# A change to a kernel

A Trainium2 kernel in Tile. Each change is traced through the code before it is run; then its result is given, and at the end why.

## The inputs

From the reference program:

~~~python
D_MODEL = 1024
BATCH = 1
SEQ = 512
DEPTH = 1
D_MIX = D_MODEL
D_S5 = D_MIX // 2
S5_GROUP = 16
N_S5_GROUPS = D_S5 // S5_GROUP
S5_STATE = 64
D_GDN = D_MIX - D_S5
GDN_HEAD_DIM = 128
N_GDN_HEADS = D_GDN // GDN_HEAD_DIM
CONV_WIDTH = 4
CHUNK = 64
D_IN = D_S5 + 4 * D_GDN + 2 * N_GDN_HEADS
N_EXPERT_GROUPS = 4
EXPERTS_PER_GROUP = 8
N_EXPERTS = N_EXPERT_GROUPS * EXPERTS_PER_GROUP
TOP_K_IN_GROUP = 2
D_EXPERT = D_MODEL // 4
N_MOD = 6
EPS = 1e-6
DEPTH_2 = 2
N_META = 16
BLOCK = 128
PAD = BLOCK - N_META
D_RNN = D_MODEL
LRU_BLOCKS = 8
LRU_BS = D_RNN // LRU_BLOCKS
LRU_C = 8.0
CONV_A = 4
N_Q_HEADS = 16
N_KV_HEADS = 2
HEAD_DIM = 64
Q_PER_KV = N_Q_HEADS // N_KV_HEADS
WINDOW = 128
Q_DIM = N_Q_HEADS * HEAD_DIM
KV_DIM = N_KV_HEADS * HEAD_DIM
EVEN_IN = 2 * D_RNN + Q_DIM + 2 * KV_DIM
EVEN_MIX = D_RNN + Q_DIM
D_SSM = 2 * D_MODEL
SSD_HEADDIM = 64
SSD_HEADS = D_SSM // SSD_HEADDIM
SSD_GROUPS = 8
SSD_HPG = SSD_HEADS // SSD_GROUPS
SSD_STATE = 128
CONV_C = 4
def setup_inputs(seed=0):
    out = dict(first_inputs(seed))
    for name, value in second_inputs(seed + 1).items():
        if name != "x":
            out[name + "_2"] = value
    return out
def setup_inputs(seed=0):
    import zlib
    import numpy as np
    out = dict(_drawn_inputs(seed))
    spreads = {}
    factors = {'norm1_g': 3.403,
     'lam_re': 64.0,
     'log_step': 101.464,
     's5_b_re': 158.568,
     's5_b_im': 150.832,
     's5_c_re': 167.456,
     's5_c_im': 157.536,
     'w_glu': 2.837,
     'b_glu': 64.0,
     'gdn_norm_g': 3.889,
     'l0_lru_b_a_2': 33.578,
     'l0_lru_b_x_2': 8.0,
     'l0_ffn_conv_b_2': 5.375,
     'l1_ssm_conv_b_2': 7.726,
     'l1_ffn_conv_b_2': 8.0,
     'norm2_g': 6.214,
     'lam_im': 35.304}
    for name, (base, spread) in spreads.items():
        noise = np.random.default_rng([zlib.crc32(name.encode()), seed]).standard_normal(out[name].shape)
        drawn = base * np.exp(spread * noise) if base else spread * noise
        out[name] = jnp.asarray(drawn.astype(out[name].dtype))
    for name, factor in factors.items():
        out[name] = (out[name] * factor).astype(out[name].dtype)
    return out
~~~

## The kernel

This version passes the check below. Parts that the changes do not touch are left out, as marked.

~~~python
from contextlib import ExitStack, contextmanager
import concourse.bass as bass
import concourse.tile as tile
from concourse import mybir
F32 = mybir.dt.float32
F32R = mybir.dt.float32r
BF16 = mybir.dt.bfloat16
I32 = mybir.dt.int32
U32 = mybir.dt.uint32
AF = mybir.ActivationFunctionType
ALU = mybir.AluOpType
AX = mybir.AxisListType
PSUM = bass.MemoryType.PSUM
DRAM = bass.MemoryType.DRAM
EPS = 1e-6
D = 1024
T1 = 512
T2 = 528
NMETA = 16
UNIT = 1024
def f32(ap):
    return ap.bitcast(F32)
class Stream:
    def __init__(self, kb, ra=4, sa=2):
        self.kb, self.ra, self.sa = kb, ra, sa
        self.units = []
# ... lines 27 to 32 stand in the diff
        name, ap, split, width = self.units[self.nd]
        n = ap.shape[-1] if len(ap.shape) == 2 else ap.shape[-1] * ap.shape[-2]
        t = self.kb.wp.tile([128, UNIT], F32, tag="raw", bufs=self.kb.braw, name=f"raw{self.nd}")
        dst = t[:, :n]
        if len(ap.shape) == 3:
            dst = dst.rearrange("p (a b) -> p a b", a=ap.shape[1])
        self.kb.nc.sync.dma_start(dst, ap)
        self.raw[self.nd] = (t, n)
        self.nd += 1
    def _split(self):
        i = self.ns
        name, ap, split, width = self.units[i]
        t, n = self.raw.pop(i)
        nc = self.kb.nc
        if split:
            hi = self.kb.wp.tile([128, UNIT], F32R, tag="whi", bufs=self.kb.bw, name=f"whi{i}")
# ... lines 49 to 55 stand in the diff
        self.ns += 1
    def ensure(self, i):
        last = len(self.units) - 1
        while self.nd <= min(i + self.ra, last):
            self._load()
        if self.stop is not None:
            last = min(last, self.stop - 1)
        while self.ns <= min(i + self.sa, last):
            self._split()
    def take(self, name):
# ... lines 66 to 69 left out
        return self.parts.pop(i)
class PE:
    def __init__(self, tc):
        self.tc, self.fixed, self.last = tc, False, None
    def _add(self, ins):
        if self.fixed:
            if self.last is not None:
# ... lines 77 to 85 left out
    def transpose(self, *a, **k):
        return self._add(self.tc.nc.tensor.transpose(*a, **k))
class KB:
    def __init__(self, tc, ctx, args):
# ... lines 90 to 92 left out
        self.wp = ctx.enter_context(tc.tile_pool(name="wp", bufs=1))
        self.cp = ctx.enter_context(tc.tile_pool(name="cp", bufs=1))
        self.sp = ctx.enter_context(tc.tile_pool(name="sp", bufs=1))
# ... lines 96 to 120 left out
    def ps(self, tag="acc"):
        return self.pp.tile([128, self.nb, 512], F32, tag=tag, bufs=self.nps[tag], name=self.name("ps"))
    def aux(self):
        return self.ps("aux")
    def bank(self, tag):
        return self.pp.tile([128, 512], F32, tag=tag, bufs=self.nps[tag], name=self.name("pb"))
    def sb(self, shape, dt, tag, bufs):
        return self.sp.tile(shape, dt, tag=tag, bufs=bufs, name=self.name(tag))
    def phase(self, name):
        return self.tc.tile_pool(name=name, bufs=1, reuse_waits="tile")
    def x8(self, dt=F32):
        return self.sb([128, 8, T2], dt, "x8", 4)[:, :, :self.T]
    def row(self, pool, tag, bufs, dt=F32):
        return pool.tile([128, self.T], dt, tag=tag, bufs=bufs, name=self.name(tag))
    def consts(self, vecs, cst):
# ... lines 136 to 140 left out
        self.ident = self.C("ident")
# ... lines 142 to 155 left out
    def mm_step(self, ps, w, xh, xl, j, k, first, last):
        mm = self.pe.matmul
        hi, lo, m = w
        wh, wl = hi[:, j * m:(j + 1) * m], lo[:, j * m:(j + 1) * m]
# ... lines 160 to 165 left out
    def gemm(self, xh, xl, jobs, group=2, fine=False):
        i = 0
        while i < len(jobs):
# ... lines 169 to 198 left out
    def square_into(self, acc, src, first, eng=None):
        nc = self.nc
        if first:
            nc.scalar.activation(acc, src, AF.Square)
            return
        t = self.sb([128, self.T], F32, "sq", 2)
        if len(acc.shape) == 3:
            t = self.hv(t)
        nc.scalar.activation(t, src, AF.Square)
        (eng or nc.vector).tensor_tensor(acc, acc, t, op=ALU.add)
    def rstd(self, acc, n, eps=EPS):
        return self.bcast(*self.rstd_cols(acc, n, eps))
    def rstd_cols(self, acc, n, eps=EPS):
        nc = self.nc
        T = self.T
        starts = list(range(0, T - 127, 128))
        if T % 128:
            starts.append(T - 128)
        m = len(starts)
        ps = self.aux()
        for c, s in enumerate(starts):
            self.pe.matmul(ps[:, 0, c:c + 1], acc[:, s:s + 128], self.C("ones1"), start=True, stop=True)
        ms = self.sb([128, 8], F32, "ms", 2)
        nc.vector.tensor_scalar(ms[:, :m], ps[:, 0, :m], 1.0 / n, eps, op0=ALU.mult, op1=ALU.add)
        return self.rsqrt(ms[:, :m], m), starts
    def rsqrt(self, ms, m):
        nc = self.nc
        r0 = self.sb([128, 32], F32, "r0", 2)[:, :m]
        t = self.sb([128, 32], F32, "r1", 2)[:, :m]
        r = self.sb([128, 32], F32, "r2", 2)[:, :m]
# ... lines 229 to 234 left out
    def bcast(self, r, starts):
        nc = self.nc
        ps = self.aux()
        done = 0
        for c, s in enumerate(starts):
            e = s + 128
            while done < e:
                hi = done // self.H[0][1]
                off = done - hi * self.H[0][1]
                n = min(e - done, self.H[0][1] - off)
                self.pe.matmul(ps[:, hi, off:off + n], r[:, c:c + 1].to_broadcast([128, 128]),
                                 self.ident[:, done - s:done - s + n], start=True, stop=True)
                done += n
        return ps
    def residual(self, y, rps, h, gpre):
        nc = self.nc
        xh, xl = self.x8(F32R), self.x8(F32R)
        acc = self.sb([128, self.T], F32, "acc", 2)
# ... lines 253 to 257 left out
    def prenorm_chunk(self, h, k, gpre, xh, xl, acc):
        nc = self.nc
        g = gpre(k)
        nc.scalar.activation(xh[:, k], h[:, k], AF.Copy, scale=g)
        nc.vector.scalar_tensor_tensor(xl[:, k], h[:, k], g, f32(xh[:, k]), op0=ALU.mult, op1=ALU.subtract)
        self.square_into(acc, h[:, k], k == 0, nc.gpsimd)
    def rstd_sb(self, acc, n):
        rp = self.rstd(acc, n)
        r = self.sb([128, self.T], F32, "rstd", 1)
        self.nc.scalar.activation(self.hv(r), self.pv(rp), AF.Copy)
# ... lines 268 to 282 left out
def ffn(kb, pool, lay, xh, xl, acc, state):
# ... lines 284 to 288 left out
    def conv_in(q, ps):
        x = kb.row(pool, "fx", 2)
        nc.vector.tensor_tensor(kb.hv(x), kb.pv(ps), kb.hv(box["r"]), op=ALU.mult)
        a = kb.row(pool, "fa", 3)
# ... lines 293 to 298 left out
        def f(ps):
            if "r" not in box:
                box["r"] = kb.rstd_sb(acc, D)
            a = conv_in(c, ps)
            nc.scalar.activation(a, a, AF.Gelu_apprx_tanh)
            gcur[c] = a
        return f
    def evac_u(c):
        def f(ps):
            a = conv_in(22 + c, ps)
            g = gcur.pop(c)
            nc.vector.tensor_tensor(a, a, g, op=ALU.mult)
            ah[c] = kb.row(pool, "ah", 12, F32R)
            al[c] = kb.row(pool, "al", 12, F32R)
            nc.scalar.activation(ah[c], a, AF.Copy)
            nc.vector.tensor_tensor(al[c], a, f32(ah[c]), op=ALU.subtract)
# ... lines 315 to 319 left out
    yacc = kb.sb([128, T], F32, "acc", 2)
    kb.psum(3, 1)
    def evac_d(hf, m):
        def f(ps):
            y = box["y"]
            if hf == 0:
                nc.scalar.activation(kb.hv(y[:, m]), kb.pv(ps), AF.Copy)
                return
            nc.vector.tensor_tensor(kb.hv(y[:, m]), kb.pv(ps), kb.hv(y[:, m]), op=ALU.add)
            kb.square_into(yacc, y[:, m], m == 0)
            nc.scalar.activation(y[:, m], y[:, m], AF.Copy, scale=kb.V(f"{lay}_ffn_post_norm", m))
# ... lines 331 to 333 left out
    y = box["y"] = kb.x8()
# ... lines 335 to 355 left out
def exp_small(kb, out, x, n, r, i):
    ts, tt, stt = kb.nc.vector.tensor_scalar, kb.nc.vector.tensor_tensor, kb.nc.vector.scalar_tensor_tensor
    ts(r, x, 88.0, -87.3, op0=ALU.min, op1=ALU.max)
    ts(n, r, 1.4426950408889634, MAGIC, op0=ALU.mult, op1=ALU.add)
    ts(n, n, MAGIC, None, op0=ALU.subtract)
# ... lines 361 to 365 left out
        tt(out, out, r, op=ALU.mult)
# ... lines 367 to 370 left out
    tt(out, out, i.bitcast(F32), op=ALU.mult)
    ts(n, x, -87.3, None, op0=ALU.is_ge)
    tt(out, out, n, op=ALU.mult)
GELU_C = 0.7978845608028654
def gelu2(kb, out, x, t):
    nc = kb.nc
    nc.scalar.activation(t, x, AF.Square)
# ... lines 378 to 402 left out
def l0_mixer(kb, pool, xh, xl, acc, state):
# ... lines 404 to 407 left out
    def lru(dt=F32):
        return kb.row(pool, "lru", 14, dt)
    def pt(shape, tag, bufs, dt=F32):
        return pool.tile(shape, dt, tag=tag, bufs=bufs, name=kb.name(tag))
# ... lines 412 to 436 left out
        def f(ps):
            if j % 4 == 0:
                load_wax(j // 4)
            x = kb.row(pool, "tx", 2)
            scaled(ps, x)
            c = kb.row(pool, "tc", 2)
            cw = lambda t: kb.V("l0_lru_conv_w", t * 8 + j)
            nc.scalar.activation(c, x, AF.Identity, bias=kb.V("l0_lru_conv_b", j), scale=cw(3))
            for s in (1, 2, 3):
                nc.vector.scalar_tensor_tensor(c[:, s:], x[:, :-s], cw(3 - s), c[:, s:], op0=ALU.mult, op1=ALU.add)
            if j % 2 == 0:
                R2[j // 2] = pt([128, 2, T], "S", 3)
            r = R2[j // 2][:, j % 2]
            mn = kb.row(pool, "tm", 1)
            U[j] = lru()
            for w, b in ((0, "l0_lru_b_a"), (1, "l0_lru_b_x")):
                for t0, n in kb.H:
                    p = kb.bank("g")[:, :n]
                    t = slice(t0, t0 + n)
                    nc.tensor.matmul(p, wax[w][:, 128 * (j % 4):128 * (j % 4) + 128], c[:, t], start=True, stop=True)
                    if w == 0:
                        nc.scalar.activation(mn[:, t], p, AF.Relu, bias=nb[:, j:j + 1], scale=-1.0)
                        nc.scalar.activation(r[:, t], p, AF.Abs, bias=kb.V(b, j))
                    else:
                        nc.scalar.activation(U[j][:, t], p, AF.Tanh, bias=hb[:, j:j + 1], scale=0.5)
            nc.scalar.activation(r, r, AF.Tanh, scale=0.5)
            nc.scalar.activation(mn, mn, AF.Exp, scale=-1.0)
            nc.vector.scalar_tensor_tensor(r, r, 1.0, mn, op0=ALU.add, op1=ALU.mult)
            nc.vector.scalar_tensor_tensor(U[j], U[j], 1.0, c, op0=ALU.add, op1=ALU.mult)
        return f
    def recurrence(js):
        A = {}
        R = R2[js[0] // 2]
# ... lines 470 to 477 left out
        nc.scalar.activation(R, R, AF.Sqrt, scale=0.25)
# ... lines 479 to 487 left out
        nc.vector.tensor_tensor(lo, src, f32(hi), op=ALU.subtract)
# ... lines 489 to 498 left out
        def f(ps):
            x = kb.row(pool, "tx", 2)
            scaled(ps, x)
            hilo(qh[:, j], ql[:, j], x)
# ... lines 503 to 512 left out
        ps = [kb.bank("t") for _ in range(2)]
# ... lines 514 to 536 left out
        ps = kb.bank("t").rearrange("p (a b) -> p a b", a=2)
# ... lines 538 to 548 left out
    def attention_block(i):
        t0, n = QB[i]
        lo = max(NMETA, t0 - 128)
# ... lines 552 to 564 left out
        ps = kb.bank("t")
# ... lines 566 to 572 left out
    def softmax(blk, kv, j0):
        t0, n, nk, kk, kc, ch, vh, vl, dist = blk
        S = pt([128, 4, 248], "S", 3)
# ... lines 576 to 615 left out
    def attention():
        todo = None
        for i in range(len(QB)):
            blk = attention_block(i)
            for kv in range(2):
                for j0 in (0, 4):
                    S = softmax(blk, kv, j0)
                    if todo:
                        values(*todo)
                    todo = (blk, kv, j0, S)
# ... lines 626 to 629 left out
        def f(ps):
            x, q = kb.row(pool, "tx", 2), kb.row(pool, "tc", 2)
            scaled(ps, x)
            gelu2(kb, x, x, q)
            nc.vector.scalar_tensor_tensor(U[j], x, 0.5, U[j], op0=ALU.mult, op1=ALU.mult)
        return f
    kb.psum(2, 1, g=2)
# ... lines 637 to 642 left out
    kb.psum(2, 0, s=2, t=2)
    attention_meta()
    yacc = kb.sb([128, T], F32, "acc", 2)
    y = {}
    def evac_oa(m):
        def f(ps):
            y[m] = lru()
            nc.scalar.activation(kb.hv(y[m]), kb.pv(ps), AF.Copy)
        return f
    def evac_ob(m):
        def f(ps):
            nc.vector.tensor_tensor(kb.hv(y[m]), kb.pv(ps), kb.hv(y[m]), op=ALU.add)
            kb.square_into(yacc, y[m], m == 0)
            nc.scalar.activation(y[m], y[m], AF.Copy, scale=kb.V("l0_mix_post_norm", m))
# ... lines 657 to 689 left out
def l1_mixer(kb, pool, dram, xh, xl, acc, state):
    nc = kb.nc
    kb.psum(2, 1, s=2)
    T = kb.T
    box = {}
    def pt(shape, tag, bufs, dt=F32):
        return pool.tile(shape, dt, tag=tag, bufs=bufs, name=kb.name(tag))
    def row():
        return kb.row(pool, "row", 12)
    def scaled(ps, dst, m=128):
# ... lines 700 to 712 left out
        d, t1, t2, t3, sp, cs = r
# ... lines 714 to 724 left out
        nc.vector.tensor_tensor(t2, t2, sp, op=ALU.mult)
# ... lines 726 to 735 left out
    R = {}
    def evac_conv(key, q):
        def f(ps):
            x = kb.row(pool, "tx", 2)
            scaled(ps, x)
            c = row()
            cw = lambda t: kb.V("l1_ssm_conv_w", t * 32 + q)
            nc.scalar.activation(c, x, AF.Identity, bias=kb.V("l1_ssm_conv_b", q), scale=cw(3))
            for s in (1, 2, 3):
                nc.vector.scalar_tensor_tensor(c[:, s:], x[:, :-s], cw(3 - s), c[:, s:], op0=ALU.mult, op1=ALU.add)
            nc.scalar.activation(c, c, AF.Silu)
            R[key] = c
        return f
    def evac_z(q):
        def f(ps):
            c = row()
            scaled(ps, c)
            nc.scalar.activation(c, c, AF.Silu)
            R["z", q] = c
# ... lines 755 to 786 left out
    Y = [kb.x8() for _ in range(2)]
    def ssd(g):
        B, C = R.pop(("B", g)), R.pop(("C", g))
        xs = [R.pop(("x", 2 * g + i)) for i in range(2)]
        ps = kb.bank("s").rearrange("p (c n) -> p c n", c=4)
# ... lines 792 to 797 left out
        ps = kb.aux().rearrange("p a b -> p (a b)")[:, 84:84 + T]
# ... lines 799 to 814 left out
        nc.vector.tensor_tensor(v(xw[:, 0]), v(p0[:, :256]), cols_[:, 1, 0, h4, None].to_broadcast([128, 4, 64]),
                                op=ALU.mult)
        for i in range(2):
            p1 = kb.bank("s").rearrange("p (c n) -> p c n", c=4)
            for c in range(1, 5):
                t0, n = CK[c]
                nc.tensor.transpose(p1[:n, c - 1], xs[i][:, t0:t0 + n], kb.ident)
# ... lines 822 to 824 left out
            nc.vector.tensor_tensor(v4(xd[:L1, 1:, f]), v4(p1[:L1]),
                                    cols_[:L1, 0, 1:, h2, None].to_broadcast([L1, 4, 2, 64]), op=ALU.mult)
            nc.vector.tensor_tensor(v4(xw[:L1, 1:, f]), v4(p1[:L1, :3]),
                                    cols_[:L1, 1, 1:4, h2, None].to_broadcast([L1, 3, 2, 64]), op=ALU.mult)
        pv = pt([128, 4, 256], "pv", 1)
        cd = P.pop(("cd", g))
        for c2 in range(2):
            ps = kb.bank("s")
            for c in (2 * c2, 2 * c2 + 1):
# ... lines 834 to 836 left out
                if c == 0:
                    nc.scalar.activation(pv[:, 0], st, AF.Copy)
                    continue
                nc.vector.tensor_tensor(v(pv[:, c]), v(pv[:, c - 1]), cd[:, :, c - 1:c].to_broadcast([128, 4, 64]),
                                        op=ALU.mult)
                nc.vector.tensor_tensor(pv[:, c], st, pv[:, c], op=ALU.add)
        gacc = kb.sb([128, T], F32, "acc", 2)
        ys = []
        for i in range(2):
            d = P.pop(("d", g, i))
            for n, w in ((L0, slice(0, L0)), (L1, slice(L0, T))):
                nc.vector.tensor_tensor(d[:n, :, w], d[:n, :, w],
                                        cbm[:n, None, w].to_broadcast([n, 2, w.stop - w.start]), op=ALU.mult)
# ... lines 850 to 860 left out
            t, e = kb.row(pool, "ty", 2), P.pop(("e", g, i))
            y = Y[g // 4][:, q % 8]
            ys.append(y)
# ... lines 864 to 866 left out
            nc.vector.tensor_tensor(y, y, R.pop(("z", q)), op=ALU.mult)
# ... lines 868 to 878 left out
    yacc = kb.sb([128, T], F32, "acc", 2)
    y = {}
    def split(u, hi, lo):
        for k in range(8):
            q = 8 * u + k
            g = kb.V("l1_gate_norm", q)
            src = Y[u][:, k]
            nc.scalar.activation(hi(k), src, AF.Copy, scale=g)
            nc.vector.scalar_tensor_tensor(lo(k), src, g, f32(hi(k)), op0=ALU.mult, op1=ALU.subtract)
    def evac_o(u, m):
        def f(ps):
            if u == 0:
                y[m] = row()
                nc.scalar.activation(kb.hv(y[m]), kb.pv(ps), AF.Copy)
                return
            nc.vector.tensor_tensor(kb.hv(y[m]), kb.pv(ps), kb.hv(y[m]), op=ALU.add)
            kb.square_into(yacc, y[m], m == 0)
            nc.scalar.activation(y[m], y[m], AF.Copy, scale=kb.V("l1_mix_post_norm", m))
        return f
    for u in range(2):
        hi8 = kb.x8(F32R)
        if u == 0:
            lo8 = kb.x8(F32R)
            lo = lambda k, t=lo8: t[:, k]
        else:
            two = [pt([128, 2, T], tag, n, F32R) for tag, n in (("dec", 3), ("dec", 3), ("dec", 3), ("bc", 2))]
            lo = lambda k: two[k // 2][:, k % 2]
        hi = lambda k, t=hi8: t[:, k]
        split(u, hi, lo)
        yield from kb.gemm(hi, lo, [([(f"l1o{u}{m}", 8)], evac_o(u, m)) for m in range(8)], group=1)
# ... lines 909 to 911 left out
def ada_plan(S, a, b, k):
    for hf in range(2):
        S.plan(f"ada{b}{k}{hf}", a["w_ada"][b, k, hf], split=False)
class Ada:
    def __init__(self, kb, cs, mod):
        self.kb, self.cs, self.mod = kb, cs, mod
        self.ps = None
    def step(self, b, k):
        kb, nc = self.kb, self.kb.nc
# ... lines 921 to 928 left out
    def finish(self, b):
        kb, nc, ps = self.kb, self.kb.nc, self.ps
        rows = kb.sb([128, 512], F32, "acc", 2)
        nc.gpsimd.memset(rows, 0.0)
        for r in range(4):
# ... lines 934 to 936 left out
            else:
                nc.scalar.activation(rows[s], ps[s], AF.Copy)
        pt = kb.bank("ada")
        for i in range(4):
            kb.pe.transpose(pt[:, 128 * i:128 * i + 128], rows[:, 128 * i:128 * i + 128], kb.ident)
# ... lines 942 to 945 left out
def modulated(kb, xs, k, s, sh, xh, xl, dst):
    nc = kb.nc
    nc.vector.tensor_scalar(dst, xs, s, sh, op0=ALU.mult, op1=ALU.add)
    nc.scalar.activation(xh[:, k], dst, AF.Copy)
    nc.vector.tensor_tensor(xl[:, k], dst, f32(xh[:, k]), op=ALU.subtract)
class S5:
    def __init__(self, kb, pool, dram, big, tab):
        self.kb, self.pool, self.dram, self.nc = kb, pool, dram, kb.nc
# ... lines 954 to 957 left out
    def pt(self, shape, tag, bufs, dt=F32):
        return self.pool.tile(shape, dt, tag=tag, bufs=bufs, name=self.kb.name(tag))
    def cmul(self, o, a, b, t):
        tt = self.nc.vector.tensor_tensor
        tt(t[0], a[0], b[0], op=ALU.mult)
        tt(t[1], a[1], b[1], op=ALU.mult)
        tt(o[0], t[0], t[1], op=ALU.subtract)
        tt(t[0], a[0], b[1], op=ALU.mult)
        tt(t[1], a[1], b[0], op=ALU.mult)
        tt(o[1], t[0], t[1], op=ALU.add)
    def params(self):
        kb, nc, pt = self.kb, self.nc, self.pt
# ... lines 970 to 977 left out
        tt, ts, stt = nc.vector.tensor_tensor, nc.vector.tensor_scalar, nc.vector.scalar_tensor_tensor
        ei = pt([128, 32], "s5i", 1, I32)
        exp_small(kb, st, ls, t0, t1, ei)
        tt(ar, lr, st, op=ALU.mult)
        tt(ai, li, st, op=ALU.mult)
        exp_small(kb, mag, ar, t0, t1, ei)
        tt(rho, mag, mag, op=ALU.mult)
        tt(rho, rho, rho, op=ALU.mult)
        tt(rho, rho, rho, op=ALU.mult)
        import math
        ts(n, ai, 1.0 / (2 * math.pi), MAGIC, op0=ALU.mult, op1=ALU.add)
        ts(n, n, MAGIC, None, op0=ALU.subtract)
        c1 = 6.28125
        c2 = math.floor((2 * math.pi - c1) * 2 ** 20) / 2 ** 20
        c3 = 2 * math.pi - c1 - c2
        for cc in (c1, c2, c3):
# ... lines 994 to 997 left out
        tt(t0, t0, t0, op=ALU.mult)
# ... lines 999 to 1005 left out
        for k in (1, 2, 4):
            tmp = [big[i][:, :32 * k].rearrange("p (j g) -> p j g", g=32) for i in range(2)]
            bc = lambda ap: ap[:, None].to_broadcast([128, k, 32])
            self.cmul((P[:, 0, 8 - 2 * k:8 - k], P[:, 1, 8 - 2 * k:8 - k]), (P[:, 0, 8 - k:8], P[:, 1, 8 - k:8]),
                      (bc(P[:, 0, 8 - k]), bc(P[:, 1, 8 - k])), tmp)
        tt(t0, lr, lr, op=ALU.mult)
        tt(t1, li, li, op=ALU.mult)
        tt(t0, t0, t1, op=ALU.add)
# ... lines 1014 to 1019 left out
        for k in (1, 2, 4):
            tmp = [big[i][:, :32 * k].rearrange("p (j g) -> p j g", g=32) for i in range(2)]
            bc = lambda ap: ap[:, None].to_broadcast([128, k, 32])
# ... lines 1023 to 1040 left out
        while k < 64:
            tmp = [big[i][:, :32 * k].rearrange("p (g j) -> p g j", g=32) for i in range(2)]
            bc = lambda ap: ap[:, :, None].to_broadcast([128, 32, k])
# ... lines 1044 to 1047 left out
        sg = kb.c1("sgn")
# ... lines 1049 to 1062 left out
        tt(self.Dm, v[:, :, None].to_broadcast([16, 32, 16]),
           kb.ident[:16, None, :16].to_broadcast([16, 32, 16]), op=ALU.mult)
    def matrices(self, e):
        kb, nc, pt = self.kb, self.nc, self.pt
# ... lines 1067 to 1069 left out
        tt = nc.vector.tensor_tensor
        def build(dst, tmp, f, n, i0, i1):
            bf = lambda x: x[:, :n, g].rearrange("p j g -> p g j")[..., None].to_broadcast([128, 4, n, 16])
            bm = lambda x: m[:, x][:, :, None].to_broadcast([128, 4, n, 16])
# ... lines 1074 to 1081 left out
        ps = kb.bank("s").rearrange("p (g m) -> p g m", g=4)
        for i in range(4):
            nc.tensor.transpose(ps[:, i], BT[:, i].rearrange("p s h -> p (s h)"), kb.ident)
        B = pt([128, 4, 128], "s5B", 1)
        nc.scalar.activation(B, ps, AF.Copy)
        ps = kb.bank("s").rearrange("p (g m) -> p g m", g=4)
# ... lines 1088 to 1100 left out
    def inputs(self, q, ps):
        nc, pt = self.nc, self.pt
        u = pt([128, 8, 64], "s5u", 1)
        nc.scalar.activation(u, ps[:, 0].rearrange("p (b s) -> p s b", s=8), AF.Copy)
# ... lines 1105 to 1108 left out
    def states(self, e, r, M):
        kb, nc, pt = self.kb, self.nc, self.pt
        B, G, T = M
        g = slice(4 * e, 4 * e + 4)
        tt = nc.vector.tensor_tensor
        c, s = self.c[:, g], self.s[:, g]
        v4 = lambda ap: ap.rearrange("p (g b) -> p g b", g=4)
        perm = kb.c1("perm")
        ps = kb.bank("s")
# ... lines 1118 to 1120 left out
        nc.scalar.activation(V, ps[:, :256], AF.Copy)
        ps = kb.bank("s")
        nc.tensor.matmul(ps[:, :256], perm, V, start=True, stop=True)
        tt(v4(W), v4(ps[:, :256]), s, op=ALU.mult)
        tt(v4(V), v4(V), c, op=ALU.mult)
        tt(V, V, W, op=ALU.add)
        for i in range(4):
            nc.vector.tensor_tensor_scan(V[:, 64 * i:64 * i + 64],
                                         self.rho[:, 4 * e + i:4 * e + i + 1].to_broadcast([128, 64]),
                                         V[:, 64 * i:64 * i + 64], 0.0, op0=ALU.mult, op1=ALU.add)
        ps = kb.bank("s")
# ... lines 1132 to 1135 left out
        tt(v4(V), v4(V), c, op=ALU.mult)
        tt(x[:, :, 1:], v4(V), v4(W), op=ALU.subtract)
        return x
    def outputs(self, q, e, r, x, M):
        kb, nc, pt = self.kb, self.nc, self.pt
        B, G, T = M
        ps = kb.bank("s")
# ... lines 1143 to 1149 left out
    def row(self, q, r):
        nc, pt, kb = self.nc, self.pt, self.kb
        for e in (2 * q, 2 * q + 1):
            M = self.matrices(e)
            re = r[:, 4 * (e % 2):4 * (e % 2) + 4]
            self.outputs(q, e, re, self.states(e, re, M), M)
        y = self.Y[:, q].rearrange("p (t b) -> p t b", t=8)
        nc.scalar.dma_start(y, self.yd[q].rearrange("t h g b -> (h g) t b"))
        flat = self.Y[:, q]
        gelu2(kb, flat, flat, pt([128, 512], "s5g", 1))
        return flat
    def glu(self, ys):
        kb, nc, pt = self.kb, self.nc, self.pt
        z = kb.x8(F32R)
        zh, zl = ([z[:, 4 * i + q] for q in range(4)] for i in range(2))
        for q, y in enumerate(ys):
            nc.vector.tensor_scalar(y, y, 0.5, None, op0=ALU.mult)
            nc.scalar.activation(zh[q], y, AF.Copy)
            nc.vector.tensor_tensor(zl[q], y, f32(zh[q]), op=ALU.subtract)
        def evac(m):
            def f(ps):
                t = pt([128, 512], "s5g", 1)
                nc.scalar.activation(t, ps[:, 0], AF.Sigmoid, bias=kb.V("b_glu", m))
                nc.vector.tensor_tensor(t, ys[m], t, op=ALU.mult)
                nc.scalar.activation(ys[m].rearrange("p (b t) -> p t b", t=8)[:, ::-1], t.rearrange("p (t b) -> p t b", t=8),
                                     AF.Copy)
            return f
        yield from kb.gemm(lambda k: zh[k], lambda k: zl[k], [([(f"glu{m}", 4)], evac(m)) for m in range(4)], group=1,
                           fine=True)
class GDN:
    def __init__(self, kb, pool, out):
        self.kb, self.pool, self.nc, self.out = kb, pool, kb.nc, out
# ... lines 1182 to 1192 stand in the diff
        self.col = pt([128, 5, 4, 4], "gcol", 1)
        t = pt([128, 5, 4, 4], "gtmp", 1)
        x, sp, t1, t2, t3 = (t[:, i] for i in range(5))
# ... lines 1196 to 1205 stand in the diff
        kb.pe.matmul(flat(p[:, 1]), kb.C("ones1").to_broadcast([128, 128]), flat(x), start=True, stop=True)
        g = self.col[:, 0]
        nc.vector.tensor_copy(g, p[:, 0])
        tt(t1, p[:, 1], g, op=ALU.subtract)
        nc.scalar.activation(self.col[:, 2], t1, AF.Exp)
        nc.scalar.activation(self.col[:, 4], p[:, 1], AF.Exp)
# ... lines 1212 to 1221 stand in the diff
                nc.scalar.activation(c, p, AF.Copy, scale=cw(3))
                for s in (1, 2, 3):
                    nc.vector.scalar_tensor_tensor(c[:, s:], p[:, :-s], cw(3 - s), c[:, s:], op0=ALU.mult, op1=ALU.add)
            nc.scalar.activation(c, c, AF.Silu)
            self.R[key] = c
        return f
    def gate_z(self, h):
        def f(ps):
            z = self.pt([128, 512], "gz", 2)
            self.nc.scalar.activation(z, ps[:, 0], AF.Silu)
            self.R["z", h] = z
        return f
    def head(self, h):
        kb, nc, pt = self.kb, self.nc, self.pt
        tt = nc.vector.tensor_tensor
        c4 = lambda ap: ap.rearrange("p (c t) -> p c t", c=4)
        bank = lambda: c4(kb.bank("g"))
# ... lines 1239 to 1281 stand in the diff
                kb.pe.transpose(ps[:, c], v[:, c], kb.ident)
# ... lines 1283 to 1293 stand in the diff
            for c in range(4):
                kb.pe.matmul(ps[:, c], k[:, c], q[:, c], start=True, stop=True)
# ... lines 1296 to 1304 stand in the diff
                    kb.pe.transpose(ps[:, c], Lm[:, c], kb.ident)
                else:
                    kb.pe.matmul(ps[:, c], Lm[:, c], T[:, c], start=True, stop=True)
            W = row("gT", 2) if T is None else row("gW")
            tt(W, I4, ps, op=ALU.subtract)
# ... lines 1310 to 1318 stand in the diff
            if m < 128:
                p0 = bank()
                for c in range(4):
                    kb.pe.matmul(p0[:, c], TT[:, c], W[:, c], start=True, stop=True)
                T = row("gT", 2)
# ... lines 1324 to 1339 stand in the diff
            pv = kb.bank("g")[:, :256]
            kb.pe.matmul(pv[:, :128], TT[:, c], vb[:, c], start=True, stop=c == 0)
            if c:
# ... lines 1343 to 1349 stand in the diff
            if c < 3:
                kb.pe.matmul(pv[:, 128:], kt[:, c], vn, start=True, stop=True)
                S1 = pt([128, 128], "gS", 2)
                if c:
                    nc.vector.scalar_tensor_tensor(S1, S, cl(4)[:, c:c + 1], pv[:, 128:], op0=ALU.mult, op1=ALU.add)
# ... lines 1355 to 1372 stand in the diff
        ada_plan(S, a, 0, k)
    for j, (n, x) in enumerate(MIX1):
        if n == "ab":
            S.plan("ab", a["w_ab"], width=36)
# ... lines 1377 to 1382 left out
    for m in range(8):
        S.plan(f"o1{m}", a["w_out"][m])
def mixer1(kb, pool, dram, mod, state):
    nc, a = kb.nc, kb.a
# ... lines 1387 to 1398 stand in the diff
    for k in range(8):
        ada.step(0, k)
    acc = kb.sb([128, kb.T], F32, "acc", 2)
    for k in range(8):
# ... lines 1403 to 1408 left out
    xh, xl = kb.x8(F32R), kb.x8(F32R)
# ... lines 1410 to 1413 left out
    with kb.later(3000):
        s5 = S5(kb, pool, dram, big, kb.sb([128, 8, T2], F32, "x8", 4))
    Y = s5.Y = state["Y"] = kb.x8()
    gdn = GDN(kb, pool, lambda h: Y[:, 4 + h])
    ys = {}
    def s5_row(h):
        def f(ps):
            r = s5.inputs(h, ps)
            with kb.later(3000):
                ys[h] = s5.row(h, r)
        return f
# ... lines 1425 to 1431 stand in the diff
                f = s5_row(h)
# ... lines 1433 to 1452 stand in the diff
        j += 1
    for done in s5.glu([ys[q] for q in range(4)]):
        step()
    while step():
# ... lines 1457 to 1459 left out
def out1(kb, mod, state):
    nc = kb.nc
    Y = state["Y"]
    yh, yl = kb.x8(F32R), kb.x8(F32R)
    for k in range(8):
        nc.scalar.activation(yh[:, k], Y[:, k], AF.Copy)
        nc.vector.tensor_tensor(yl[:, k], Y[:, k], f32(yh[:, k]), op=ALU.subtract)
    state["hA"] = kb.sb([128, 8, T2], F32, "x8", 4)
    h = state["h"] = state["hA"][:, :, NMETA:]
    nc.scalar.dma_start(h, kb.a["x"])
    acc = state["acc"] = kb.sb([128, kb.T], F32, "acc", 2)
    def evac(m):
        def f(ps):
            nc.vector.scalar_tensor_tensor(h[:, m], ps[:, 0], mod[:, 16 + m:17 + m], h[:, m], op0=ALU.mult, op1=ALU.add)
            kb.square_into(acc, h[:, m], m == 0)
# ... lines 1475 to 1477 left out
def moe(kb, pool, mod, state):
    nc, a, tc = kb.nc, kb.a, kb.tc
    tt, ts, stt = nc.vector.tensor_tensor, nc.vector.tensor_scalar, nc.vector.scalar_tensor_tensor
    kb.psum(2, 2, g=1, u=2, t=1)
    def pt(shape, tag, bufs=1, dt=F32):
        return pool.tile(shape, dt, tag=tag, bufs=bufs, name=kb.name(tag))
# ... lines 1484 to 1491 left out
    def load(n):
        while pos[0] < min(n, len(order)):
# ... lines 1494 to 1498 left out
    h, acc = state["h"], state["acc"]
    rps = kb.rstd(acc, D)
    m = kb.x8()
# ... lines 1502 to 1509 left out
    mh, ml = (flat(kb.sb([128, 8, T2], F32R, "x8", 4)) for _ in range(2))
    for c in range(4):
        for hf in range(2):
            ps = kb.ps()[:, 0]
            for k in range(4):
                nc.tensor.transpose(ps[:, 128 * k:128 * k + 128], m[:, 4 * hf + k, 128 * c:128 * c + 128], kb.ident)
            w = slice(512 * hf, 512 * hf + 512)
            nc.scalar.activation(mh[:, c, w], ps, AF.Copy)
            tt(ml[:, c, w], ps, f32(mh[:, c, w]), op=ALU.subtract)
    lr = pt([128, 512], "PT0")[:36]
    nc.scalar.activation(lr, pr[:36, 0], AF.Copy)
    ps = kb.bank("g")[:, :144].rearrange("p (c e) -> p c e", c=4)
    for c in range(4):
        nc.tensor.transpose(ps[:, c], lr[:, 128 * c:128 * c + 128], kb.ident[:36, :36])
    lg = pt([128, 4, 36], "lg")
    nc.vector.tensor_copy(lg, ps)
    def first(o, x, top, rev, n):
        t = pt([128, 4], "fm", 2)
        tt(o, x, top[:, :, None].to_broadcast([128, 4, n]), op=ALU.is_equal)
        tt(o, o, rev[:, None].to_broadcast([128, 4, n]), op=ALU.mult)
        nc.vector.tensor_reduce(t, o, axis=AX.X, op=ALU.max)
        tt(o, rev[:, None].to_broadcast([128, 4, n]), t[:, :, None].to_broadcast([128, 4, n]), op=ALU.is_equal)
    gl, el = lg[:, :, :4], lg[:, :, 4:].rearrange("p c (g e) -> p c g e", g=4)
    gm, gs, v1, v2, w0, w1, t4 = (pt([128, 4], f"r4{i}") for i in range(7))
# ... lines 1534 to 1536 left out
    tt(ge, gl, gm[:, :, None].to_broadcast([128, 4, 4]), op=ALU.subtract)
# ... lines 1538 to 1540 left out
    tt(se, el, og[..., None].to_broadcast([128, 4, 4, 8]), op=ALU.mult)
    sel, o1, o2 = (pt([128, 4, 8], f"r8{i}") for i in range(3))
    nc.vector.tensor_reduce(sel, se.rearrange("p c g e -> p c e g"), axis=AX.X, op=ALU.add)
    nc.vector.tensor_reduce(v1, sel, axis=AX.X, op=ALU.max)
    first(o1, sel, v1, C("rev"), 8)
    stt(sel, o1, -1e30, sel, op0=ALU.mult, op1=ALU.add)
    nc.vector.tensor_reduce(v2, sel, axis=AX.X, op=ALU.max)
    first(o2, sel, v2, C("rev"), 8)
    tt(w1, v2, v1, op=ALU.subtract)
    nc.scalar.activation(w1, w1, AF.Exp)
    ts(t4, w1, 1.0, None, op0=ALU.add)
    tt(t4, t4, gs, op=ALU.mult)
    nc.vector.reciprocal(w0, t4)
    tt(w1, w1, w0, op=ALU.mult)
    OO = [pt([128, 4, 4, 8], f"OO{i}") for i in range(2)]
    for o, oe in zip(OO, (o1, o2)):
        tt(o, og[..., None].to_broadcast([128, 4, 4, 8]), oe[:, :, None].to_broadcast([128, 4, 4, 8]), op=ALU.mult)
    OO = [o.rearrange("p c g e -> p c (g e)") for o in OO]
    Ob = pt([128, 4, 32], "Ob", 1, BF16)
    tt(Ob, OO[0], OO[1], op=ALU.add)
# ... lines 1561 to 1563 left out
    ps = kb.bank("g")[:, :160].rearrange("p (c e) -> p c e", c=5)
# ... lines 1565 to 1571 left out
    tt(code, ps[:, :4], C("e512")[:, None].to_broadcast([128, 4, 32]), op=ALU.add)
# ... lines 1573 to 1576 left out
        tt(OO[i], OO[i], code, op=ALU.mult)
        nc.vector.tensor_reduce(sl[:, i], OO[i], axis=AX.X, op=ALU.add)
    rows = []
    for x, (src, tag) in enumerate(((sl[:, 0], "sq"), (sl[:, 1], "sq"), (w0, "acc"), (w1, "acc"))):
        rp = kb.bcast(src, [0, 128, 256, 384])
        r = kb.sb([128, 512], F32, tag, 2)
        nc.scalar.activation(r, rp[:, 0], AF.Copy)
        rows.append(r)
# ... lines 1585 to 1587 left out
    nc.vector.tensor_tensor_scan(cum, kb.C("ones1").to_broadcast([128, 32]), cum, 0.0, op0=ALU.mult, op1=ALU.add)
    sj = pt([128, 8, 8], "sj")
    tt(sj, sl.rearrange("p i c -> p (i c)")[:, None].to_broadcast([128, 8, 8]),
       C("j2048")[:, :, None].to_broadcast([128, 8, 8]), op=ALU.subtract)
    macc = m
    def gather(io, s, n):
# ... lines 1594 to 1600 left out
        for k0 in range(0, 8, per):
            ps = kb.bank("g").rearrange("p (k s) -> p k s", k=per)
            for k in range(per):
                f = slice(128 * (k0 + k), 128 * (k0 + k) + 128)
# ... lines 1605 to 1607 left out
            for i, o in enumerate(out):
                nc.scalar.activation(o[:, k0:k0 + per], ps[:, :, 128 * i:128 * i + 128], AF.Copy)
        return out
    def pair(xs, w, pc):
        ps = kb.bank("u")
# ... lines 1613 to 1628 left out
        for f in range(2):
            nc.tensor.transpose(p2[:, f], g[:, 128 * f:128 * f + 128], kb.ident)
        gt = pt([128, 2, 128], "actT", 2)
        nc.scalar.activation(gt, p2, AF.Copy)
        yh, yl = (kb.wp.tile([128, 1024], F32R, tag=t, bufs=kb.bw, name=kb.name(t)) for t in ("whi", "wlo"))
        for n in range(2):
# ... lines 1635 to 1640 left out
            nc.scalar.activation(yh[:, o], py, AF.Copy, scale=ws[:, 0:1])
            stt(yl[:, o], py, ws[:, 0:1], f32(yh[:, o]), op0=ALU.mult, op1=ALU.subtract)
        return yh, yl, PT
    def combine(parts, first):
        for f in range(8):
# ... lines 1646 to 1649 left out
            if first:
                nc.scalar.activation(macc[:, f], ps, AF.Copy)
# ... lines 1652 to 1656 left out
    for p in range(16):
        j = p // 2
        w = []
        for e in (2 * p, 2 * p + 1):
            w.append([W.pop((e, u)) for u in range(6)])
        parts.append(pair(xs[j][p % 2], w, C("pcol")[:, p:p + 1]))
# ... lines 1663 to 1669 left out
    def items(cnt, wtag, bufs):
# ... lines 1671 to 1675 left out
        for x in range(2):
            e, pv, ba = (s[:, x, i:i + 1] for i in range(3))
            if x:
                c1 = pt([128, 1], "itc", 2)
                ts(c1, cnt, 1.0, None, op0=ALU.add)
                cnt = c1
# ... lines 1682 to 1685 left out
            tt(pv, cnt, pv, op=ALU.subtract)
# ... lines 1687 to 1707 left out
    for i in range(NX // 2):
        c = pt([128, 1], "cn", 2)
        nc.vector.memset(c, 2.0 * i)
        parts.append(items(c, "ew", ring))
# ... lines 1712 to 1724 left out
def block1_end(kb, mod, state):
# ... lines 1726 to 1728 left out
    acc = kb.sb([128, kb.T], F32, "acc", 2)
# ... lines 1730 to 1737 left out
    xh, xl = kb.x8(F32R), kb.x8(F32R)
    acc = kb.sb([128, kb.T], F32, "acc", 2)
# ... lines 1740 to 1742 left out
def network(tc, a):
    with ExitStack() as ctx:
        kb = KB(tc, ctx, a)
# ... lines 1746 to 1749 left out
        S = kb.S
# ... lines 1751 to 1768 left out
        xh, xl, acc = block1_end(kb, mod, st)
# ... lines 1770 to 1774 left out
        def reload(d):
            h = kb.x8()
# ... lines 1777 to 1800 left out
def _vec_specs():
    s = []
    for l in ("l0", "l1"):
        for n in ("mix_pre_norm", "mix_post_norm", "ffn_pre_norm", "ffn_post_norm"):
            s.append((f"{l}_{n}", 8))
# ... lines 1806 to 1812 left out
def _layout():
# ... lines 1814 to 1819 left out
    for n, w in (("ident", 128), ("tri", 128), ("ones1", 1), ("mhalf", 32), ("mbias", 32), ("dist0", 120), ("dist1", 224),
# ... lines 1821 to 1843 left out
def pack(np, inp):
# ... lines 1845 to 1848 left out
        elif n in ("c", "norm1_g", "norm2_g", "normf_g", "b_ada", "conv_w", "b_glu", "gdn_norm_g"):
# ... lines 1850 to 1853 left out
        elif n in ("l1_dt_bias", "l1_a_log"):
# ... lines 1855 to 1867 left out
    for i in range(3):
        t0, n = QB[i]
        lo = max(NMETA, t0 - 128)
# ... lines 1871 to 1891 left out
    c1 = np.zeros((128, C1W), np.float32)
    for i, m in enumerate(LV):
        same = p[:, None] // m == p[None] // m
# ... lines 1895 to 1926 left out
    ab = np.zeros((D, 36), np.float32)
# ... lines 1928 to 1966 left out
~~~

## The check

Each version is built for the chip and then run in the instruction-level simulator with its race detector on. The run must end, and the outputs must be finite and agree with the reference within bounds. A version can fail by a data race, a semaphore race, a deadlock, NaN or inf, wrong values, a read of memory that it has not written, or a refusal by the build. The simulator fills memory that was never written with NaN and refuses most reads of bytes that still belong to an earlier tile. Tile gives a tile its slot at its first write; tiles of one tag take their slots in the order in which the code first writes them, while other ready work may be reordered; a deadlock over slots is found when the kernel is built.

## Change 1, to the kernel above

~~~diff
--- before.py
+++ after.py
@@ -27,6 +27,7 @@
         self.pos = self.nd = self.ns = 0
         self.raw, self.parts = {}, {}
         self.stop = None
+        self.lo = kb.nc.gpsimd
     def plan(self, name, ap, split=True, width=128):
         self.units.append((name, ap, split, width))
     def _load(self):
@@ -49,7 +50,7 @@
             lo = self.kb.wp.tile([128, UNIT], F32R, tag="wlo", bufs=self.kb.bw, name=f"wlo{i}")
             with self.kb.tc.high_priority():
                 nc.scalar.activation(hi[:, :n], t[:, :n], AF.Copy)
-                nc.vector.tensor_tensor(lo[:, :n], t[:, :n], f32(hi[:, :n]), op=ALU.subtract)
+                self.lo.tensor_tensor(lo[:, :n], t[:, :n], f32(hi[:, :n]), op=ALU.subtract)
             self.parts[i] = (hi, lo, width)
         else:
             self.parts[i] = (t, None, width)
@@ -1182,11 +1183,13 @@
         self.R = {}
     def pt(self, shape, tag, bufs, dt=F32):
         return self.pool.tile(shape, dt, tag=tag, bufs=bufs, name=self.kb.name(tag))
-    def gates(self, ps):
+    def take_gates(self, ps):
+        self.ab = self.pt([128, 512], "gE", 1)[:36]
+        self.nc.scalar.activation(self.ab, ps[:36, 0], AF.Copy)
+    def gates(self):
         kb, nc, pt = self.kb, self.nc, self.pt
         tt = nc.vector.tensor_tensor
-        ab = pt([128, 512], "gE", 1)[:36]
-        nc.scalar.activation(ab, ps[:36, 0], AF.Copy)
+        ab = self.ab
         p = kb.bank("g")[:, :144].rearrange("p (c x) -> p c x", c=4)
         for c in range(4):
             kb.pe.transpose(p[:, c], ab[:, 128 * c:128 * c + 128], kb.ident[:36, :36])
@@ -1196,10 +1199,12 @@
         hb = lambda n: kb.V(n, 0, 4)[:, None].to_broadcast([128, 4, 4])
         tt(x, p[:, :, :4], hb("dt_bias"), op=ALU.add)
         nc.scalar.activation(t3, p[:, :, 32:36], AF.Tanh, scale=0.5)
+        yield 0
         nc.vector.tensor_scalar(self.col[:, 1], t3, 0.5, 0.5, op0=ALU.mult, op1=ALU.add)
         softplus(kb, sp, x, t1, t2, t3)
         nc.scalar.activation(t1, hb("a_log"), AF.Exp)
         nc.vector.scalar_tensor_tensor(x, sp, -1.0, t1, op0=ALU.mult, op1=ALU.mult)
+        yield 26
         p = kb.bank("g")[:, :32].rearrange("p (a c h) -> p a c h", a=2, c=4)
         flat = lambda ap: ap.rearrange("p c h -> p (c h)")
         kb.pe.matmul(flat(p[:, 0]), kb.C("tri"), flat(x), start=True, stop=True)
@@ -1212,10 +1217,11 @@
         t = self.col[:, 3]
         nc.scalar.activation(t, g, AF.Exp)
         tt(t, t, self.col[:, 1], op=ALU.mult)
+        yield 2
     def conv(self, key, q):
         kb, nc = self.kb, self.nc
         def f(ps):
-            c = self.pt([128, 512], "gc", 4)
+            c = self.pt([128, 512], "gc", 7)
             p = ps[:, 0]
             cw = lambda t: kb.V("conv_w", t * 12 + q)
             with kb.tc.high_priority():
@@ -1239,43 +1245,43 @@
         row = lambda tag, bufs=1: c4(pt([128, 512], tag, bufs))
         cl = lambda i: self.col[:, i, :, h]
         colb = lambda i: self.col[:, i, :, h, None].to_broadcast([128, 4, 128])
-        k, q, v, z = (self.R.pop((n, h)) for n in "kqvz")
+        k = self.R.pop(("k", h))
         starts = [0, 128, 256, 384]
-        sq = {}
-        for n, x in (("k", k), ("q", q)):
-            sq[n] = kb.sb([128, 512], F32, "sq", 2)
-            nc.scalar.activation(sq[n], x, AF.Square)
-        rk = kb.rstd_cols(sq["k"], 1.0)
-        yield
+        def square(x):
+            t = kb.sb([128, 512], F32, "sq", 2)
+            nc.scalar.activation(t, x, AF.Square)
+            return t
+        rk = kb.rstd_cols(square(k), 1.0)
+        yield 1
         gb = c4(kb.bcast(cl(0), starts)[:, 0])
-        E, Eb, eb = row("gE"), row("gEb"), row("geb")
+        E, eb = row("gE"), row("geb")
         for c in range(4):
             nc.vector.tensor_scalar(E[:, c], gb[:, c], cl(0)[:, c:c + 1], 0.0, op0=ALU.subtract, op1=ALU.min)
         nc.scalar.activation(E, E, AF.Exp)
         nc.scalar.activation(eb, gb, AF.Exp)
         tt(E, E, kb.C("tri")[:, None].to_broadcast([128, 4, 128]), op=ALU.mult)
-        yield
+        yield 1
         tt(k, k, kb.bcast(*rk)[:, 0], op=ALU.mult)
-        yield
-        rq = kb.rstd_cols(sq["q"], 1.0 / 128, 128 * EPS)
-        yield
+        yield 1
         bb = c4(kb.bcast(cl(1), starts)[:, 0])
-        tt(Eb, E, bb, op=ALU.mult)
-        k, q, v = c4(k), c4(q), c4(v)
-        yield
+        L = row("gL")
+        tt(L, E, bb, op=ALU.mult)
+        k = c4(k)
+        yield 1
         ps = bank()
         for c in range(4):
             kb.pe.matmul(ps[:, c], k[:, c], k[:, c], start=True, stop=True)
-        L = row("gL")
-        tt(L, ps, Eb, op=ALU.mult)
-        yield
+        tt(L, ps, L, op=ALU.mult)
+        yield 1
         I4 = kb.ident[:, None].to_broadcast([128, 4, 128])
         T = TT = None
         todo = []
+        q, v = (c4(self.R.pop((n, h))) for n in "qv")
+        kt, QK = row("gkt"), row("gQK")
+        vb, kg, qd = v, k, q
         def f():
-            tt(q, q, c4(kb.bcast(*rq)[:, 0]), op=ALU.mult)
+            self.rq = kb.rstd_cols(square(q.rearrange("p c t -> p (c t)")), 1.0 / 128, 128 * EPS)
         todo.append(f)
-        vb, kg, kt, QK, qd = (row(n) for n in ("gvb", "gkg", "gkt", "gQK", "gqd"))
         def f():
             ps = bank()
             for c in range(4):
@@ -1283,11 +1289,7 @@
             tt(vb, ps, colb(1), op=ALU.mult)
         todo.append(f)
         def f():
-            ps = bank()
-            for c in range(4):
-                kb.pe.transpose(ps[:, c], k[:, c], kb.ident)
-            tt(kg, ps, colb(3), op=ALU.mult)
-            tt(kt, ps, colb(2), op=ALU.mult)
+            tt(q, q, c4(kb.bcast(*self.rq)[:, 0]), op=ALU.mult)
         todo.append(f)
         def f():
             ps = bank()
@@ -1296,9 +1298,16 @@
             tt(QK, ps, E, op=ALU.mult)
             nc.gpsimd.tensor_tensor(qd, q, eb, op=ALU.mult)
         todo.append(f)
+        def f():
+            ps = bank()
+            for c in range(4):
+                kb.pe.transpose(ps[:, c], k[:, c], kb.ident)
+            tt(kt, ps, colb(2), op=ALU.mult)
+            tt(kg, ps, colb(3), op=ALU.mult)
+        todo.append(f)
         for lv, m in enumerate(LV):
             Lm = row("gLm", 2)
-            tt(Lm, L, kb.c1("lm", lv)[:, None].to_broadcast([128, 4, 128]), op=ALU.mult)
+            nc.gpsimd.tensor_tensor(Lm, L, kb.c1("lm", lv)[:, None].to_broadcast([128, 4, 128]), op=ALU.mult)
             ps = bank()
             for c in range(4):
                 if T is None:
@@ -1310,9 +1319,9 @@
             if T is None:
                 T, TT = W, row("gTT", 2)
                 tt(TT, I4, Lm, op=ALU.subtract)
-                yield
+                yield 1
                 continue
-            yield
+            yield 2
             p1 = bank()
             for c in range(4):
                 kb.pe.matmul(p1[:, c], W[:, c], TT[:, c], start=True, stop=True)
@@ -1324,16 +1333,18 @@
                 nc.vector.tensor_copy(T, p0)
             TT = row("gTT", 2)
             nc.scalar.activation(TT, p1, AF.Copy)
-            yield
+            yield 1
             if todo:
                 todo.pop(0)()
-                yield
+                yield 1
+            else:
+                yield 1
         ps = bank()
         for c in range(4):
             kb.pe.matmul(ps[:, c], kg[:, c], TT[:, c], start=True, stop=True)
         kc = row("gkc")
         nc.scalar.activation(kc, ps, AF.Copy, scale=-1.0)
-        yield
+        yield 1
         S = None
         po = bank()
         for c in range(4):
@@ -1343,7 +1354,7 @@
                 kb.pe.matmul(pv[:, :128], kc[:, c], S, start=False, stop=True)
             vn = pt([128, 128], "gvn", 2)
             nc.scalar.activation(vn, pv[:, :128], AF.Copy)
-            yield
+            yield 1
             kb.pe.matmul(po[:, c], vn, QK[:, c], start=True, stop=c == 0)
             if c:
                 kb.pe.matmul(po[:, c], S, qd[:, c], start=False, stop=True)
@@ -1355,18 +1366,19 @@
                 else:
                     nc.vector.tensor_copy(S1, pv[:, 128:])
                 S = S1
-            yield
-        o = self.out(h)
+            yield 1
+        o, z = self.out(h), self.R.pop(("z", h))
         nc.scalar.activation(c4(o), po, AF.Copy)
         a = kb.sb([128, 512], F32, "sq", 2)
         nc.scalar.activation(a, o, AF.Square)
         r = kb.rstd_cols(a, 128)
-        yield
+        yield 1
         rp = kb.bcast(*r)
         nc.vector.scalar_tensor_tensor(o, o, kb.V("gdn_norm_g"), rp[:, 0], op0=ALU.mult, op1=ALU.mult)
         tt(o, o, z, op=ALU.mult)
-        yield
-MIX1 = [("ab", 0)] + [(n, h) for h in range(4) for n in "kqvzu"]
+        yield 1
+MIX1 = [(x[:-1], int(x[-1])) for x in
+        "ab0 k0 q0 v0 u0 z0 k1 q1 v1 u1 z1 k2 q2 v2 u2 u3 z2 k3 q3 v3 z3".split()]
 def mix1_plan(S, a):
     w = a["w_in"]
     for k in range(8):
@@ -1387,12 +1399,12 @@
     kb.psum(2, 2, g=2, s=1, ada=1)
     def pt(shape, tag, bufs, dt=F32):
         return pool.tile(shape, dt, tag=tag, bufs=bufs, name=kb.name(tag))
+    x = kb.x8()
+    for k in range(8):
+        nc.scalar.dma_start(x[:, k], a["x"][:, k])
     c1 = pt([128, C1W], "c1", 1)
     nc.scalar.dma_start(c1, a["c1"])
     kb.c1 = lambda n, i=0: c1[:, C1[n] + 128 * i:C1[n] + 128 * i + (1 if n == "sgn" else 128)]
-    x = kb.x8()
-    for k in range(8):
-        nc.scalar.dma_start(x[:, k], a["x"][:, k])
     cs = pt([128, 8], "cs", 1)
     nc.scalar.activation(cs, kb.V("c", 0, 8), AF.Silu)
     ada = Ada(kb, cs, mod)
@@ -1425,7 +1437,7 @@
     def jobs():
         for n, h in MIX1:
             if n == "ab":
-                f = gdn.gates
+                f = gdn.take_gates
             elif n == "z":
                 f = gdn.gate_z(h)
             elif n == "u":
@@ -1433,20 +1445,25 @@
             else:
                 f = gdn.conv((n, h), {"q": 0, "k": 4, "v": 8}[n] + h)
             yield [(n if n == "ab" else f"{n}{h}", 8)], f
-    heads = []
+    heads, wait = [], [0]
     def step():
-        while heads:
-            if next(heads[0], True) is None:
-                return True
-            heads.pop(0)
-        return False
+        wait[0] -= 1
+        while heads and wait[0] <= 0:
+            n = next(heads[0], None)
+            if n is None:
+                heads.pop(0)
+            else:
+                wait[0] = n
+        return bool(heads)
     j = 0
     kb.pe.fix(True)
     for done in kb.gemm(*X, list(jobs()), group=2, fine=True):
         if not done:
             step()
             continue
-        if MIX1[j][0] == "z":
+        if MIX1[j][0] == "ab":
+            heads.append(gdn.gates())
+        elif MIX1[j][0] == "v":
             heads.append(gdn.head(MIX1[j][1]))
         if 3 <= j < 19:
             ada.step(1 + (j - 3) // 8, (j - 3) % 8)
~~~

### Trace

1. Hunks in order.
   - `Stream` gains `self.lo = kb.nc.gpsimd`. `_split` writes the `wlo` tile with it.
   - `gates` splits into `take_gates` (ab in tag `gE`) and a generator with yields 0, 26, 2.
   - `gc` goes from 4 to 7 buffers.
   - `head` drops `gEb`, `gvb`, `gkg`, `gqd`. It writes in place (`vb, kg, qd = v, k, q`), reorders `todo`, pops q, v, z later and puts `Lm` on gpsimd.
   - Yields carry step counts, and `step` counts them down.
   - `MIX1` is reordered, and the `x` loads precede `c1`.

2. `self.lo.tensor_tensor(lo[:, :n], t[:, :n], f32(hi[:, :n]), ...)`: are the operands legal? All three are `wp` tiles in SBUF, so the no-PSUM rule for GpSimd in the Trainium skill's PSUM page is not touched. The inputs are fp32 and the output is F32R. The passing code already runs gpsimd subtract-class ops in fp32 (`qd`, and `square_into` with `nc.gpsimd`), though no printed line has gpsimd write F32R. The Trainium skill does not refuse such a write. `kb.nc` must exist when `Stream` is built; lines 90 to 92 are left out, so this stays a small open risk.

3. `Lm` on gpsimd: `L` is a `pool` tile, `kb.c1("lm", lv)` a slice of SBUF `c1`, `Lm` a `pool` tile. Nothing is in PSUM. Each core's 16 partitions of `L` come from DVE, and Tile supplies that cross-engine wait.

4. `gE` has one buffer and now serves `ab` first. `take_gates` runs as the evac of job 0, and `ab` is read only by the four transposes of the first gates step. `heads.append(gdn.gates())` happens at `ab`, before any head, so `E = row("gE")` is written after the generator has ended. The slot is free then.

5. `step` by hand. First call: `wait` is -1 or lower, `next` gives 0, which is not None, so `wait[0] = 0` and the loop goes on at once to `yield 26`. After 26 calls the cumulative sums are traced and 2 comes back. Then None pops the generator, and the next head starts in the same call. Does any bare `yield` remain, which would drop a head early? Every former bare `yield` in `head` appears in the diff, with a number or, at the old `rq` line, removed. `while step():` ends when `heads` is empty, so the tail is drained.

6. In-place reuse. The `todo` order is: rq from raw q; transpose v, then `vb` over v; scale q; `QK` from k and q, then `qd` over q; transpose k, then `kt`, then `kg` over k. The k·k product for `L` is before all of these. `QK` reads k before the last item overwrites it, and q before `qd` does. `square(q...)` reads unscaled q and k. Each overwriting op reads its value from PSUM or elementwise, so the numbers match the old ones. `L` likewise holds E·bb, then `tt(L, ps, L)`: the same product, with one PSUM input each time.

7. Are five `todo` items consumed before `kg` is used? One is popped per level after the first. With `T = I - Lm` at the first level, exactness wants m = 2, and `if m < 128` shows the last is 128, which gives 7 levels and 6 pops. Five fit. `LV` itself is left out.

8. `self.rq` spans only the `vb` item, which calls no `rstd_cols`, so the double-buffered `r2` is not overrun. `sq` has two buffers, and each `square` tile is consumed by the `rstd_cols` call beside it.

9. Space: `gc` adds three rows of 2 KiB; four rows leave. The net is 2 KiB less. PSUM tags are unchanged (2+2+2+1+1 = 8).

10. `MIX1` has 21 entries as before: ab, four each of k, q, v, u, z. `"ab0"` splits to ("ab", 0). The plan and jobs loop over the same list, so stream names agree. The first two jobs are one group, then each job is its own: ab k0 | q0 | v0 | u0 | z0 | k1 | q1 | v1 | u1 | z1 | k2 | q2 | v2 | u2 | u3 | z2 | k3 | q3 | v3 | z3.

11. Can the fixed PE order cycle with `gc` slots? A head costs 5 + 1 + 6·4 + 1 + 8 + 2 = 41 steps, and gates 28. Let r be steps per job after the first group; the lines of `gemm` that set it are left out. Old code: q1, the fifth `gc` tile, needed a slot three jobs after head 0 was appended, and v0, the first to be freed, was needed until about step 13. So 3r is not far below 13; with 8 k-steps to a job, r is 8. New: the 8th `gc` tile, q2, wants k0, free at about 28 + 31 = 59 steps after group 1; q2 comes 11 jobs after, 88 steps. v2 wants v0, about 66 against 96. k3 wants q0, about 67 against 128. q3 wants k1, about 100 against 136; v3 wants v1, about 107 against 144. No slot wait points at later PE work.

12. z2 wants z0, read last at step 69, against 120. z3 wants z1, at 110, against about 152.

13. Could `self.R.pop(("z", h))` come before the z job? Head 2 is the tight one, as z2 comes three jobs after v2. Its pop is at max(96, 110) + 40 = 150; z2 is done at 120. Head 0 pops at 68, z0 at 32; head 1 at 109, z1 at 72; head 3 at 191, z3 near 152. A failure would need r near 14 or more, and no printed line suggests it.

14. `u2 u3` are two jobs in a row. The s5 tiles follow code order, and the printed S5 matmuls use `nc.tensor`, outside the fixed `kb.pe` chain, so u3's evac can wait on row 2 without blocking it. Tag `s` remains S5's only.

15. `x` before `c1` changes only DMA issue order on the scalar queue; readers wait on their own tiles.

16. Weighing: no fault was found. The riskiest new access is the late pop of z together with 7 `gc` slots, closed by the order in `MIX1` under r near 8. The residue is the unseen step rate and the gpsimd F32R write. The forecast is a pass.

Verdict before the run: it passes the check (chance of passing: 79 in 100).

### Result

The version passed the check.

## Why change 1 passed

A near version deadlocked:

~~~text
DeadlockException: Deadlock detected!
Tile gc_143_1219 (needed by I-1220, InstActivation from kernel.py::1228) is waiting for a slot of tag 'gc' of pool 'mix1' (bufs=4); all of that tag's slots are held by gc_125_1116, gc_39_619, gc_44_688, gc_46_721.
Tile ps_162_1342 (needed by I-1345, InstMatmult from kernel.py::86) is waiting for a slot of tag 'acc' of pool 'pp_1' (bufs=2); all of that tag's slots are held by ps_126_1134, ps_144_1237.
Tile raw42_1555 (needed by I-1556, InstDMACopy from kernel.py::40) is waiting for a slot of tag 'raw' of pool 'wp' (bufs=3); all of that tag's slots are held by raw38_1238, raw39_1330, raw41_1343.
[cut]
~~~

From that version to this one:

~~~diff
--- before.py
+++ after.py
@@ -1222,5 +1222,5 @@
         kb, nc = self.kb, self.nc
         def f(ps):
-            c = self.pt([128, 512], "gc", 4)
+            c = self.pt([128, 512], "gc", 7)
             p = ps[:, 0]
             cw = lambda t: kb.V("conv_w", t * 12 + q)
~~~

The easiest place to break was the slot ring of tag `gc`. With `vb, kg, qd = v, k, q`, head 0's k, q and v tiles stay in use until late in the head: `kg` until the `kc` matmuls, `vb` and `qd` through the chunk loop. The old separate rows let those tiles go earlier, so four slots sufficed.

The near version differs only in `"gc", 4`. Its message shows gc_143_1219 waiting while gc_39, gc_44, gc_46 and gc_125 hold all four slots; in `MIX1` order these are likely k0, q0, v0 and k1, and the waiter q1. Its evacuation is stuck, both `acc` slots stay held, and ps_162_1342 gets none. `kb.pe.fix(True)` likely keeps head 0's `kc` matmuls, which would free k0, behind that matmul; the body of `_add` is left out.

With `"gc", 7`, tiles k0 to k2 fill the ring and q2 is the first to reuse k0. By the trace's estimate that is 88 steps against k0's release near 59. On the same estimate q1 falls at 48, before 59, which agrees with the deadlock. The rule is Tile's, and the message fits it: a slot frees only after its tile's last access, here a read.

On a chip. No chip run of this version is shown, and a pass in the simulator leaves that open.

The trace in hindsight. The forecast was right. Step 11 decided it, with steps 12 and 13 for `gz`; its counts of 41 and 28 recount correctly. Step 2 errs: "subtract-class ops in fp32 (`qd`, and `square_into`...)"; the first is `ALU.mult`, the second `ALU.add`. Step 6 says that `square(q...)` reads unscaled q and k; it reads q alone, and k, squared at the start of `head`, is already scaled by then, which does not change the step's conclusion. Steps 11 to 13 rest on a guessed 8 steps per job, since the deciding `gemm` lines are left out. Step 7 assumes seven levels, and step 14 infers order from unseen code. The pass settles, for the simulator, the F32R write by gpsimd, the existence of `kb.nc`, and the late pop of z. No second fault was named.

To carry over. When separate result tiles are replaced by in-place writes into a ring tag, count each ring tile's new last reader and check that the next tile to take its slot comes after that reader in the fixed PE order.
